# A change to a kernel

A Trainium2 kernel in Tile. Each change is traced through the code before it is run; then its result is given, and at the end why.

## The inputs

From the reference program:

~~~python
D_MODEL = 1024
BATCH = 1
SEQ = 256
DEPTH = 2
N_MIXERS = 2
ROPE_THETA = 500000.0
ROT_DIM = 16
Q_BLOCK = 128
NORM_EPS = 1e-6
NEG_INF = -1e30
DA_HEAD_DIM = 64
DA_V_DIM = 2 * DA_HEAD_DIM
DA_HEADS = D_MODEL // DA_V_DIM
NSA_HEAD_DIM = 64
NSA_HEADS = D_MODEL // NSA_HEAD_DIM
NSA_KV_GROUPS = 2
NSA_HEADS_PER_GROUP = NSA_HEADS // NSA_KV_GROUPS
NSA_CMP_BLOCK = 32
NSA_CMP_STRIDE = 16
NSA_CMP_HIDDEN = 4 * NSA_HEAD_DIM
NSA_SEL_BLOCK = 64
NSA_TOP_N = 16
NSA_WINDOW = 512
NSA_FORCE = 1e4
NSA_IN_DIM = NSA_HEADS * NSA_HEAD_DIM + 6 * NSA_KV_GROUPS * NSA_HEAD_DIM + 3 * NSA_HEADS
MOE_GROUPS = 4
MOE_EXPERTS_PER_GROUP = 8
MOE_EXPERTS = MOE_GROUPS * MOE_EXPERTS_PER_GROUP
MOE_TOP_K = 2
MOE_HIDDEN = D_MODEL // 4
HEAD_DIM = 64
D_MIX = D_MODEL
GROUP_W = D_MIX // 4
N_HEADS_A = GROUP_W // HEAD_DIM
N_HEADS_B = GROUP_W // HEAD_DIM
N_GROUPS_C = 4
N_GROUPS_D = 4
MOBA_BLOCK = 256
MOBA_TOPK = 3
QBLOCK = 128
ROPE_DIM = HEAD_DIM // 4
SGU_CHUNK = 128
D_FF = 2816
def setup_inputs(seed=0):
    out = dict(first_inputs(seed))
    for name, value in second_inputs(seed + 1).items():
        if name != "x":
            out[name + "_2"] = value
    return out
def setup_inputs(seed=0):
    import zlib
    import numpy as np
    out = dict(_drawn_inputs(seed))
    spreads = {}
    factors = {'diff_lambda': 7.032,
     'diff_subln_g': 4.088,
     'nsa_cmp_pos': 27.484,
     'nsa_cmp_b1': 31.457,
     'moe_b_group': 22.791,
     'moe_b_expert': 22.981,
     'b_forget_2': 64.0,
     'sgu_ln_g_2': 8.0,
     'sgu_ln_b_2': 31.315,
     'sgu_b_2': 3.593,
     'conv_b_2': 6.704,
     'pool_scale_2': 3.676}
    for name, (base, spread) in spreads.items():
        noise = np.random.default_rng([zlib.crc32(name.encode()), seed]).standard_normal(out[name].shape)
        drawn = base * np.exp(spread * noise) if base else spread * noise
        out[name] = __import__('jax').numpy.asarray(drawn.astype(out[name].dtype))
    for name, factor in factors.items():
        out[name] = (out[name] * factor).astype(out[name].dtype)
    return out
~~~

## The kernel

This version passes the check below. Parts that the changes do not touch are left out, as marked.

~~~python
import math
from contextlib import ExitStack
import numpy as np
import concourse.bass as bass
import concourse.tile as tile
from concourse import mybir
F32 = mybir.dt.float32
F32R = mybir.dt.float32r
BF16 = mybir.dt.bfloat16
I32 = mybir.dt.int32
AF = mybir.ActivationFunctionType
OP = mybir.AluOpType
AX = mybir.AxisListType
PSUM = bass.MemoryType.PSUM
S = 256
D = 1024
KT = D // 128
DEPTH = 2
# ... lines 19 to 21 left out
ALPHA = (2 * DEPTH) ** 0.25
DFF = 2816
NE = 32
# ... lines 25 to 34 stand in the diff
                  ("ada_b1", 48), ("nsa_cmp_pos", 32), ("ln1_g_2", 16), ("ln1_b_2", 16), ("ln2_g_2", 16), (None, 256),
                  ("conv_b_2", 88), ("ln2_b_2", 16), ("final_g", 8), ("diff_subln_g", 1), ("nsa_cmp_b1", 4),
                  ("sgu_b_2", 8), (None, 384),
                  ("conv_w_2", 264), ("pool_scale_2", 4)):
    if _name is None:
        _row = _n
        continue
# ... lines 42 to 58 stand in the diff
    cf[:, C_ID:C_ID + 128] = np.eye(128)
    cf[:, C_NEG:C_NEG + 128] = np.where(p[None, :] > p[:, None], np.float32(NEG), 0)
    cf[:, C_UINC:C_UINC + 128] = p[:, None] <= p[None, :]
    inv_freq = (np.float32(500000.0) ** (-np.arange(0, 16, 2, dtype=np.float32) / np.float32(16))).astype(np.float32)
    pos = np.arange(S, dtype=np.float32)
    ang = pos[:, None] * inv_freq[None, :]
    cos, sin = np.cos(ang).astype(np.float32), np.sin(ang).astype(np.float32)
    cs = np.stack([np.concatenate([cos, cos], 1), np.concatenate([-sin, sin], 1)], 1)
    cf[:, C_CS:C_CS + 64] = cs.reshape(2, 128, 32).transpose(1, 0, 2).reshape(128, 64)
    cf[:, C_INVF:C_INVF + 8] = inv_freq
# ... lines 69 to 77 stand in the diff
    n = np.arange(16)
    ok = (16 * n[None, None, :] + 31 <= tq[:, :, None]) & (n < 15)
    cf[:, C_CMPN:C_CMPN + 32] = np.where(ok, 0, np.float32(NEG)).reshape(128, 32)
    cf[:, C_CMPM:C_CMPM + 32] = ok.reshape(128, 32)
    cf[:, C_BLK:C_BLK + 8] = (p[:, None] // 16) == np.arange(8)[None, :]
    cf[:, C_LSEL:C_LSEL + 4] = (p[:, None] < 8) & (p[:, None] % 4 == np.arange(4)[None, :])
    t = np.arange(S)
    band = np.zeros((S, 4, S), np.float32)
    for g, win in enumerate(POOL_WINDOWS):
        cnt = np.minimum(t + 1, win).astype(np.float32)
# ... lines 88 to 93 left out
def emit(tc, A, out, dbg=None):
# ... lines 95 to 97 left out
    with ctx:
        cons = ctx.enter_context(tc.tile_pool(name="cons", bufs=1))
        wp = ctx.enter_context(tc.tile_pool(name="wp", bufs=RING))
        sp = ctx.enter_context(tc.tile_pool(name="sp", bufs=2))
        hp = ctx.enter_context(tc.tile_pool(name="hp", bufs=8))
        tp = ctx.enter_context(tc.tile_pool(name="tp", bufs=2))
        ps = ctx.enter_context(tc.tile_pool(name="ps", bufs=4, space=PSUM))
        def con(shape, name, dt=F32):
            return cons.tile(shape, dt, name=name, tag=name)
        def heap(shape, name, dt=F32):
            return hp.tile(shape, dt, name=name, tag="heap")
        def tmp(shape, name, dt=F32, bufs=None):
            n = int(np.prod(shape[1:])) * (2 if dt == BF16 else 4)
            if n > 1024:
                assert n <= 2048, (name, n)
                return tp.tile(shape, dt, name=name, tag="t2k", bufs=T2)
            if n > 384:
                return tp.tile(shape, dt, name=name, tag="t1k", bufs=T1)
            return tp.tile(shape, dt, name=name, tag=name, bufs=bufs or 2)
        def bank(shape, name, tag="ps", dt=F32):
            return ps.tile(shape, dt, name=name, tag=tag, bufs=4)
# ... lines 119 to 121 left out
        mm = nc.tensor.matmul
        def copy(o, i, eng=0):
            if eng == 0:
                act(o, i, AF.Copy)
            else:
                dve.tensor_copy(o, i)
# ... lines 128 to 130 left out
        cf = con([128, C_END], "cf")
# ... lines 132 to 157 left out
        ident = cf[:, C_ID:C_ID + 128]
        identb = con([128, 128], "identb", BF16)
        dve.tensor_copy(identb, ident)
        negb = con([128, 128], "negb", BF16)
        dve.tensor_copy(negb, cf[:, C_NEG:C_NEG + 128])
        uinc = cf[:, C_UINC:C_UINC + 128]
        ustrb = con([128, 128], "ustrb", BF16)
        dve.tensor_sub(ustrb, uinc, ident)
        onesb = con([128, 128], "onesb", BF16)
        dve.memset(onesb, 1.0)
        ones = con([128, 128], "ones")
# ... lines 169 to 175 stand in the diff
        dve.memset(epsc[:, 1:2], LN_EPS)
        vecT = con([128, N_VEC * 128], "vecT")
        def vector_columns(t):
            p = bank([128, 128], "pvec")
            nc.tensor.transpose(p, vec[:, t, :], ident)
# ... lines 181 to 184 left out
        XT = con([128, KT, S], "XT")
        for k2 in range(KT // 2):
# ... lines 187 to 192 left out
        def wload(src, shape, name="w"):
# ... lines 194 to 196 left out
        def split(w, shape):
            hi = sp.tile(shape, F32R, name="whi", tag="whi")
            lo = sp.tile(shape, F32R, name="wlo", tag="wlo")
# ... lines 200 to 205 left out
        def hilo(src, shape, name):
            hi = heap(shape, name + "h", F32R)
            lo = heap(shape, name + "l", F32R)
            return hi, lo
# ... lines 210 to 215 left out
        def proj_nat(hh, hl, W, groups, evac, fill=None):
# ... lines 217 to 233 left out
        def proj_T(hh, hl, chunk, evac, fill=None, korder=tuple(range(KT))):
# ... lines 235 to 247 left out
        modT = [con([128, 6, KT], f"modT{i}") for i in range(DEPTH)]
        cR = con([128, KT, 32], "cR")
        def cond():
# ... lines 251 to 253 left out
        def ada(i, v):
            box = []
            def step(c):
# ... lines 257 to 267 left out
                row = tmp([128, 256], "adarow")
                act(row, p, AF.Copy)
                p2 = bank([128, 2, 128], "padaT")
                for h in range(2):
                    nc.tensor.transpose(p2[:, h, :], row[:, h * 128:(h + 1) * 128], ident)
                o = modT[i][:, v, :].rearrange("p (i h) -> p i h", h=2)
                src = p2.rearrange("p h (i q) -> p i h q", q=32)[:, :, :, 0]
                bias = VC(f"ada_b{i}", v * KT, KT).rearrange("p (i h) -> p i h", h=2)
                dve.tensor_add(o, src, bias)
            return [lambda c=c: step(c) for c in range(4)]
# ... lines 278 to 297 stand in the diff
            return r
        def affine(o, x, scale, bias, on_dve):
            if on_dve:
# ... lines 301 to 325 stand in the diff
            return evac
        def rope(v, heads, cos2, sin2, eng):
            t1 = tmp([128, 8, 16], "rot1")[:, :heads, :]
            t2 = tmp([128, 8, 16], "rot2")[:, :heads, :]
            eng.tensor_mul(t2[:, :, 0:8], v[:, :, 8:16], sin2[:, None, 0:8].to_broadcast([128, heads, 8]))
            eng.tensor_mul(t2[:, :, 8:16], v[:, :, 0:8], sin2[:, None, 8:16].to_broadcast([128, heads, 8]))
            eng.tensor_mul(t1, v[:, :, 0:16], cos2[:, None, :].to_broadcast([128, heads, 16]))
# ... lines 333 to 413 left out
        def diff_attention(hh, hl, gate, fill):
# ... lines 415 to 431 left out
            def evac(b, c0, n, p):
# ... lines 433 to 439 left out
                                  qT[:, 4 * (g % 2):4 * (g % 2) + 4, :], False)
                elif b == 1 and g < 4:
                    qk_transposes(lambda j, bb: kn[:, bb, (4 * (g % 2) + j) * 128:(4 * (g % 2) + j) * 128 + 128], 4,
# ... lines 443 to 449 stand in the diff
                mask(s0, s1)
                p0, p1, r = softmax(s0, s1)
                dve.tensor_scalar(r[:, :, 1], r[:, :, 1], lamf, None, op0=OP.mult)
                for b, p in ((0, p0), (1, p1)):
                    n = 128 * b + 128
                    pool.tensor_mul(p[:, 1, :], p[:, 1, :], r[:, b, 1:2].to_broadcast([128, n]))
                    dve.scalar_tensor_tensor(p[:, 0, :], p[:, 0, :], r[:, b, 0:1], p[:, 1, :], op0=OP.mult,
                                             op1=OP.subtract)
                return p0, p1
            def head_out(h, pp):
                p0, p1 = pp
                at = transpose_p(p0[:, 0, :], p1[:, 0, :], h % 2)
                po = bank([128, S], "pov")
                c = slice(h * 128, h * 128 + 128)
                mm(po, vn[:, 0, c], at[:, 0:256], start=True, stop=False, skip_group_check=True)
                mm(po[:, 128:256], vn[:, 1, c], at[:, 256:384], start=False, stop=True, skip_group_check=True)
# ... lines 466 to 473 stand in the diff
                cur = head_scores(h)
                if prev is not None:
                    head_out(h - 1, prev)
                prev = cur
                fill(1)
            head_out(7, prev)
            g8 = tmp([128, 1], "subg")
            dve.tensor_scalar(g8, VC("diff_subln_g"), 1.0 - (0.8 - 0.6), None, op0=OP.mult)
            for q in range(2):
# ... lines 483 to 492 stand in the diff
            W = A["nsa_w_in"][0]
            qn = heap([128, 2, 8, 2, 64], "nqn")
            kv = heap([128, 2, 816], "nkv")
            KZ = heap([128, 2, 2, S], "nkz")
            pool.memset(KZ, 0.0)
            XK = heap([128, 2, 1024], "ncx")
            X = XK[:, 0].rearrange("p (j m c) -> p j m c", j=2, m=16)
# ... lines 500 to 632 left out
            def pair_out(h, pp):
                po = bank([128, S], "pov")
                at = {}
# ... lines 636 to 638 left out
                for g in range(2):
                    mm(po[64 * g:64 * g + 64, :], VB[:, g, h, :], PcT[:, g, :], start=True, stop=False,
                       skip_group_check=True)
                for br in range(2):
                    for g in range(2):
                        c = 384 + 256 * br + 64 * g
                        mm(po[64 * g:64 * g + 64, :], kv[:, 0, c:c + 64], at[g, br][:, 0:256], start=False, stop=False,
                           skip_group_check=True)
# ... lines 647 to 652 left out
            for h in range(8):
# ... lines 654 to 657 left out
                fill(2)
            def chunk(j):
                w = wp.tile([128, KT, 256], F32, name="w", tag="w")
                for g in range(2):
                    nc.sync.dma_start(w[64 * g:64 * g + 64],
                                      A["nsa_w_out"][0, 512 * g:512 * g + 512, 256 * j:256 * j + 256]
# ... lines 664 to 672 stand in the diff
            bg, be = A["moe_b_group"][i], A["moe_b_expert"][i]
            nc.sync.dma_start(br_[i][:, 0:4], bass.AP(tensor=bg.tensor, offset=bg.offset, ap=[[0, 128], [1, 4]]))
            nc.sync.dma_start(br_[i][:, 4:36], bass.AP(tensor=be.tensor, offset=be.offset, ap=[[0, 128], [1, 32]]))
        def first_of_max(o, x, w, axis_shape):
            n = axis_shape[-1]
            m = tmp([128, 2], "fm_m", bufs=6)
            dve.tensor_reduce(m, x, axis=AX.X, op=OP.max)
            e = tmp([128, 2, 8], "fm_e")[:, :, :n]
            dve.tensor_tensor(e, x, m[:, :, None].to_broadcast([128, 2, n]), op=OP.is_equal)
            dve.tensor_mul(e, e, w[:, None, :].to_broadcast([128, 2, n]))
            m2 = tmp([128, 2], "fm_m2")
# ... lines 684 to 710 stand in the diff
            gm = first_of_max(oh_g, G, cf[:, C_W4:C_W4 + 4], [4])
            eg = tmp([128, 2, 4], "eg", bufs=1)
            dve.tensor_sub(eg, G, gm[:, :, None].to_broadcast([128, 2, 4]))
            act(eg, eg, AF.Exp)
            pt = tmp([128, 2], "ptop", bufs=1)
            dve.tensor_reduce(pt, eg, axis=AX.X, op=OP.add)
            dve.reciprocal(pt, pt)
# ... lines 718 to 727 left out
            m2 = first_of_max(o2, le2, w8, [8])
# ... lines 729 to 753 left out
            pq = bank([64, 2, 32], "pcnt")
            for b in range(2):
                mm(pq[:, 0, :], onesb[:, 0:64], memb[:, b, 0, :], start=(b == 0), stop=(b == 1), skip_group_check=True)
            for b in range(2):
                mm(pq[:, 1, 0:1], memb[:, b].rearrange("p c e -> p (c e)"), onesb[:, 0:1], start=False, stop=(b == 1),
# ... lines 759 to 779 stand in the diff
            mm(pr[:, 1, :], ustrb, memb[:, 1, 0, :], start=False, stop=True, skip_group_check=True)
            rc = tmp([128, 2, 2, 32], "rc", bufs=1)
            dve.scalar_tensor_tensor(rc[:, :, 0, :], pr, 1.0, mem, op0=OP.add, op1=OP.mult)
            dve.tensor_scalar(rc[:, :, 0, :], rc[:, :, 0, :], -1.0, None, op0=OP.add)
# ... lines 784 to 790 left out
            for b in range(2):
                mm(prs[:, b].rearrange("p c e -> p (c e)"), rcT[:, b, :], Q2, start=True, stop=True,
                   skip_group_check=True)
# ... lines 794 to 797 left out
            dve.tensor_copy(rem, prs[:, :, 1, :])
            for c in range(3):
# ... lines 800 to 824 stand in the diff
                        k = 2 * k2 + kk
                        for b in range(2):
# ... lines 827 to 833 stand in the diff
                    p = bank([128, 2, 128], "pPT", dt=BF16)
                    for b in range(2):
                        nc.tensor.transpose(p[:, b, :], Pb[:, b, rows], identb)
# ... lines 837 to 844 stand in the diff
                               start=(b == 0), stop=(b == 1), skip_group_check=True)
                    cws = tmp([128, 1], "cws", bufs=4)
                    dve.tensor_reduce(cws, p, axis=AX.X, op=OP.add)
# ... lines 848 to 920 stand in the diff
        def dump(name):
            if name in dbg:
                nc.sync.dma_start(dbg[name], XT)
        def layer_norm(g, b, last=False):
            mu = bank([128, S], "pmean")
            for k in range(KT):
                mm(mu, mean1, XT[:, k, :], start=(k == 0), stop=(k == KT - 1))
# ... lines 928 to 934 stand in the diff
            for k2 in range(KT // 2):
                s = slice(2 * k2, 2 * k2 + 2)
                dve.tensor_mul(XT[:, s, :], XT[:, s, :], r[:, None, :].to_broadcast([128, 2, S]))
                for k in (2 * k2, 2 * k2 + 1):
                    affine(XT[:, k, :], XT[:, k, :], g[:, k:k + 1], b[:, k:k + 1], k % 4 == 3)
                if not last:
# ... lines 941 to 1129 left out
        def ffn(l, hh, hl):
# ... lines 1131 to 1141 left out
            def up(j):
                u = []
                for side in range(2):
                    c0 = DFF * side + 256 * j
                    w = wload(kp(Wu[:, c0:c0 + 256]), [128, KT, 256])
                    wh, wl = split(w, [128, KT, 256])
                    p = bank([128, 2, S], "pup")
                    for k in range(KT):
                        for m in range(2):
                            c = slice(m * 128, m * 128 + 128)
                            mm3(p[:, m, :], wh[:, k, c], wl[:, k, c], hh[:, k, :], hl[:, k, :],
                                k == 0 and m == 0, k == KT - 1)
                    u.append([conv(p[:, m, :], (DFF * side) // 128 + 2 * j + m, f"cv{side}{m}") for m in range(2)])
                ah = tmp([128, 2, S], "fah", F32R)
                al = tmp([128, 2, S], "fal", F32R)
                for m in range(2):
                    act(u[0][m], u[0][m], AF.Silu)
                    if j == NJ - 1 and m == 1:
                        preload(AF.Sqrt, u[0][m][:, 0:1])
                    dve.tensor_mul(u[0][m], u[0][m], u[1][m])
                    act(ah[:, m, :], u[0][m], AF.Copy)
                    dve.tensor_sub(al[:, m, :], u[0][m], ah[:, m, :])
                return ah, al
            def down(j, P):
                ah, al = P
                w = wload(kp(Wd[256 * j:256 * j + 256, :]), [128, 2, D])
                wh, wl = split(w, [128, 2, D])
                for f in range(2):
                    for m in range(KT):
                        c = slice(128 * m, 128 * m + 128)
                        mm3(acc[m // 2][:, m % 2, :], wh[:, f, c], wl[:, f, c], ah[:, f, :], al[:, f, :],
                            j == 0 and f == 0 and m % 2 == 0, j == NJ - 1 and f == 1)
            prev = None
            for j in range(NJ):
# ... lines 1176 to 1178 left out
                prev = cur
# ... lines 1180 to 1185 left out
        def fill(n):
            for _ in range(n):
                if jobs:
                    jobs.pop(0)()
        vector_columns(0)
        cond()
        jobs += ada(0, 0) + ada(0, 1)
# ... lines 1193 to 1199 stand in the diff
        for v in range(2):
            jobs += ada(1, v)
        jobs += [lambda: second_small(0)]
# ... lines 1203 to 1221 stand in the diff
            s = slice(2 * k2, 2 * k2 + 2)
            dve.tensor_mul(XT[:, s, :], XT[:, s, :], r[:, None, :].to_broadcast([128, 2, S]))
            for k in (2 * k2, 2 * k2 + 1):
                act(XT[:, k, :], XT[:, k, :], AF.Copy, scale=fg[:, k:k + 1])
            act(hh[:, s, :], XT[:, s, :], AF.Copy)
            dve.tensor_sub(hl[:, s, :], XT[:, s, :], hh[:, s, :])
        dump("d_first")
        for l in range(DEPTH):
            mixer(l, hh, hl)
            hh, hl = layer_norm(VC("ln1_g_2", l * KT, KT), VC("ln1_b_2", l * KT, KT))
            dump(f"d_mix{l}")
            ffn(l, hh, hl)
            hh, hl = layer_norm(VC("ln2_g_2", l * KT, KT), VC("ln2_b_2", l * KT, KT), last=(l == DEPTH - 1))
# ... lines 1235 to 1262 left out
~~~

## The check

Each version is built for the chip and then run in the instruction-level simulator with its race detector on. The run must end, and the outputs must be finite and agree with the reference within bounds. A version can fail by a data race, a semaphore race, a deadlock, NaN or inf, wrong values, a read of memory that it has not written, or a refusal by the build. The simulator fills memory that was never written with NaN and refuses most reads of bytes that still belong to an earlier tile. Tile gives a tile its slot at its first write; tiles of one tag take their slots in the order in which the code first writes them, while other ready work may be reordered; a deadlock over slots is found when the kernel is built.

## Change 1, to the kernel above

~~~diff
--- before.py
+++ after.py
@@ -25,10 +25,11 @@
 MAGIC = 12582912.0
 RING, T1, T2 = 7, 9, 6
 NSPLIT = 2
-SLOT_ORDER = ["w"] * RING + ["whi", "wlo"] * 2 + ["heap"] * 3
+TAIL = 12
+COND = 16
 POOL_WINDOWS = (2, 4, 8, 16)
-C_ID, C_NEG, C_UINC, C_CS, C_INVF, C_IOTA, C_W8, C_W4, C_CMPN, C_CMPM, C_BLK, C_LSEL, C_IB, C_KR, C_KC, C_EC, C_END = \
-    np.cumsum([0, 128, 128, 128, 64, 8, 256, 8, 4, 32, 32, 8, 4, 64, 32, 1, 1]).tolist()
+C_ID, C_NEG, C_UINC, C_CS, C_INVF, C_IOTA, C_W8, C_W4, C_CMPN, C_CMPM, C_BLK, C_LSEL, C_IB, C_MR, C_KR, C_MC, C_KC, C_EC, C_CAP, C_M8, C_G8, C_END = \
+    np.cumsum([0, 128, 128, 128, 64, 8, 256, 8, 4, 32, 32, 8, 4, 64, 32, 32, 1, 1, 1, 32, 8, 240]).tolist()
 VEC_ROWS = {}
 _row = 0
 for _name, _n in (("c", 8), ("ada_b0", 48), ("norm_g", 32), (None, 128),
@@ -42,17 +43,24 @@
     VEC_ROWS[_name] = _row
     _row += _n
 N_VEC = 6
-def _heavy(r):
-    return [(0, 128, r, 0)]
-def _pair(r):
-    return [(0, 64, r, 0), (64, 64, r + 1, 0)]
-def _quad(r, n=4):
-    return [(32 * i, 32, r + i, 0) for i in range(n)]
-def _mixed(r, x):
-    return [(0, 64, r, 0), (64, 32, r, 64), (96, 32, x, 0)]
-PASSES = [_heavy(0), _pair(7), _heavy(1), _quad(15), _mixed(5, 30), _pair(9), _heavy(2), _quad(19), _pair(11),
-          _mixed(6, 31), _quad(23), _heavy(3), _pair(13), _quad(27, 3), _heavy(4)]
-REST = [[(0, 128, r, 128)] for r in range(3)]
+NS = 4
+ND = NE - NS
+CAP = [128, 128, 96] + [64] * 4 + [32] * 21 + [64] * NS
+def _heavy(r, s=0):
+    return [(0, 128, r, s)]
+def _pair(r, q, s=0):
+    return [(0, 64, r, s), (64, 64, q, s)]
+def _quad(rs, s=0):
+    return [(32 * i, 32, r, s) for i, r in enumerate(rs)]
+STATIC = [_pair(ND, ND + 1), _pair(ND + 2, ND + 3)]
+PASSES = [_quad(range(24, 28)), _heavy(0), _quad(range(8, 12)), _heavy(1), _quad(range(12, 16)),
+          _pair(3, 4), _quad(range(16, 20)), _pair(5, 6), [(0, 64, 2, 0), (64, 32, 2, 64), (96, 32, 7, 0)],
+          _quad(range(20, 24))]
+REST = [[_heavy(0, 128), _heavy(1, 128), [(0, 64, 2, 96), (64, 32, 2, 160)]],
+        [_pair(3, 4, 64), [(0, 32, 5, 64), (32, 32, 6, 64), (64, 32, 7, 32), (96, 32, 8, 32)],
+         _quad(range(9, 13), 32), _quad(range(13, 15), 32)],
+        [x for e in range(ND, NE) for x in (_heavy(e, 64), [(0, 64, e, 192)])]]
+REST_RANKS = [(0, 3), (3, 15), (ND, NE)]
 def shape_constants():
     p = np.arange(128)
     cf = np.zeros((128, C_END), np.float32)
@@ -69,9 +77,15 @@
     cf[:, C_IOTA:C_IOTA + 256] = np.arange(256)
     q = np.arange(64)
     cf[:, C_IB:C_IB + 64] = np.where(p[:, None] // 32 == q[None, :] // 32, q[None, :] % 32, -1)
-    cf[:, C_KR:C_KR + 32] = 31 - np.arange(32)
-    cf[:, C_KC] = 31 - p % 32
+    e = np.arange(32)
+    cf[:, C_MR:C_MR + 32] = np.where(e < NS, 0, 32)
+    cf[:, C_KR:C_KR + 32] = np.where(e < NS, -1 - e, 31 - e)
+    cf[:, C_MC] = np.where(p % 32 < NS, 0, 32)
+    cf[:, C_KC] = np.where(p % 32 < NS, -1 - p % 32, 31 - p % 32)
     cf[:, C_EC] = p % 32
+    cf[:, C_CAP:C_CAP + 32] = CAP
+    cf[:, C_M8:C_M8 + 8] = p[:, None] % 8 == np.arange(8)[None, :]
+    cf[:, C_G8:C_G8 + 240] = np.arange(240)[None, :] == 112 + p[:, None] // 8
     cf[:, C_W8:C_W8 + 8] = 8 - np.arange(8)
     cf[:, C_W4:C_W4 + 4] = 4 - np.arange(4)
     tq = p[:, None] + np.arange(2)[None, :] * 128
@@ -169,7 +183,7 @@
         dve.memset(ones, 1.0)
         mean1 = con([128, 128], "mean1")
         dve.memset(mean1, 1.0 / D)
-        mean2 = con([128, 128], "mean2")
+        mean2 = con([128, 1], "mean2")
         dve.memset(mean2, 1.0 / 128)
         epsc = con([128, 2], "epsc")
         dve.memset(epsc[:, 0:1], EPS)
@@ -278,20 +292,22 @@
         def preload(func, after):
             d = tmp([128, 1], "preload")
             act(d, after, func, scale=0.0, bias=epsc[:, 0:1])
-        def rstd_of(src, eps_col, mean):
+        def rstd_cols(src, eps_col):
             sq = heap([128, KT, S], "sq")
-            p = bank([128, S], "pss")
+            p = bank([128, 2], "pss")
             for k2 in range(KT // 2):
                 act(sq[:, 2 * k2:2 * k2 + 2, :], src[:, 2 * k2:2 * k2 + 2, :], AF.Square)
                 for k in (2 * k2, 2 * k2 + 1):
-                    mm(p, mean, sq[:, k, :], start=(k == 0), stop=(k == KT - 1))
-            sd = tmp([128, S], "sd")
+                    for b in range(2):
+                        mm(p[:, b:b + 1], sq[:, k, 128 * b:128 * b + 128], mean1[:, 0:1], start=(k == 0 and b == 0),
+                           stop=(k == KT - 1), skip_group_check=True)
+            sd = tmp([128, 2], "sd")
             act(sd, p, AF.Sqrt, bias=epsc[:, eps_col:eps_col + 1])
-            pt = bank([128, 2, 32], "psd")
-            for b in range(2):
-                nc.tensor.transpose(pt[:, b, :], sd[0:32, b * 128:(b + 1) * 128], ident[0:32, 0:32])
             rt = tmp([128, 2], "rt")
-            dve.reciprocal(rt, pt[:, :, 0])
+            dve.reciprocal(rt, sd)
+            return rt
+        def rstd_of(src, eps_col):
+            rt = rstd_cols(src, eps_col)
             r = bank([128, S], "prs")
             for b in range(2):
                 nc.tensor.transpose(r[:, b * 128:(b + 1) * 128], rt[:, b:b + 1].to_broadcast([128, 128]), ident)
@@ -301,25 +317,23 @@
                 dve.tensor_scalar(o, x, scale, bias, op0=OP.mult, op1=OP.add)
             else:
                 act(o, x, AF.Identity, scale=scale, bias=bias)
-        def mod_norm(i, which, want_f32):
-            r = rstd_of(XT, 0, mean1)
+        def mod_scale(i, which):
             a = tmp([128, KT], "nscale")
             dve.scalar_tensor_tensor(a, modT[i][:, 3 * which + 1, :], 1.0, VC("norm_g", (2 * i + which) * KT, KT),
                                      op0=OP.add, op1=OP.mult)
-            sh = modT[i][:, 3 * which, :]
+            return a
+        def mod_norm(i):
+            a = mod_scale(i, 0)
+            sh = modT[i][:, 0, :]
+            r = rstd_of(XT, 0)
             h = heap([128, KT, S], "h")
-            hh = hl = None
-            if not want_f32:
-                hh, hl = hilo(None, [128, KT, S], "h")
-            for k2 in range(KT // 2):
-                s = slice(2 * k2, 2 * k2 + 2)
-                dve.tensor_mul(h[:, s, :], XT[:, s, :], r[:, None, :].to_broadcast([128, 2, S]))
-                for k in (2 * k2, 2 * k2 + 1):
-                    affine(h[:, k, :], h[:, k, :], a[:, k:k + 1], sh[:, k:k + 1], k % 4 == 3)
-                if not want_f32:
-                    act(hh[:, s, :], h[:, s, :], AF.Copy)
-                    dve.tensor_sub(hl[:, s, :], h[:, s, :], hh[:, s, :])
-            return h if want_f32 else (hh, hl)
+            hh, hl = hilo(None, [128, KT, S], "h")
+            for k in range(KT):
+                dve.scalar_tensor_tensor(h[:, k, :], XT[:, k, :], a[:, k:k + 1], r, op0=OP.mult, op1=OP.mult)
+                act(hh[:, k, :], h[:, k, :], AF.Identity, bias=sh[:, k:k + 1])
+                dve.scalar_tensor_tensor(hl[:, k, :], h[:, k, :], sh[:, k:k + 1], hh[:, k, :], op0=OP.add,
+                                         op1=OP.subtract)
+            return hh, hl
         def add_gated(gate):
             def evac(m, p):
                 dve.scalar_tensor_tensor(XT[:, m, :], p, gate[:, m:m + 1], XT[:, m, :], op0=OP.mult, op1=OP.add)
@@ -443,7 +457,7 @@
                                   lambda j: kz[g % 2][:, j:j + 2, :, :], True)
             proj_nat(hh, hl, W, [(512 * g, 512) for g in range(6)], evac, fill)
             oT = heap([128, 8, S], "doT")
-            ss = heap([128, 8, S], "dss")
+            ss = tmp([128, 8, 2], "dss", bufs=1)
             oh, ol = hilo(None, [128, 8, S], "do")
             def head_scores(h):
                 s0, s1 = scores(qT[:, h, :], kz[h // 4][:, h % 4, :, :], "acc")
@@ -466,8 +480,10 @@
                 copy(oT[:, h, :], po, 0)
                 sq = tmp([128, S], "dsq")
                 act(sq, po, AF.Square)
-                p2 = bank([128, S], "pdss")
-                mm(p2, mean2, sq, start=True, stop=True)
+                p2 = bank([128, 2], "pdss")
+                for b in range(2):
+                    mm(p2[:, b:b + 1], sq[:, 128 * b:128 * b + 128], mean2, start=(b == 0), stop=True,
+                       skip_group_check=True)
                 dve.tensor_copy(ss[:, h, :], p2)
             prev = None
             for h in range(8):
@@ -483,10 +499,16 @@
                 s = slice(4 * q, 4 * q + 4)
                 act(ss[:, s, :], ss[:, s, :], AF.Sqrt, bias=epsc[:, 0:1])
                 dve.reciprocal(ss[:, s, :], ss[:, s, :])
-                dve.tensor_mul(oT[:, s, :], oT[:, s, :], ss[:, s, :])
-                dve.tensor_scalar(oT[:, s, :], oT[:, s, :], g8, None, op0=OP.mult)
-                act(oh[:, s, :], oT[:, s, :], AF.Copy)
-                dve.tensor_sub(ol[:, s, :], oT[:, s, :], oh[:, s, :])
+                for h in range(4 * q, 4 * q + 4, 2):
+                    p = bank([128, 2, S], "pdr")
+                    for hh_ in range(2):
+                        for b in range(2):
+                            nc.tensor.transpose(p[:, hh_, 128 * b:128 * b + 128],
+                                                ss[:, h + hh_, b:b + 1].to_broadcast([128, 128]), ident)
+                    t = slice(h, h + 2)
+                    dve.scalar_tensor_tensor(oT[:, t, :], oT[:, t, :], g8, p, op0=OP.mult, op1=OP.mult)
+                    act(oh[:, t, :], oT[:, t, :], AF.Copy)
+                    dve.tensor_sub(ol[:, t, :], oT[:, t, :], oh[:, t, :])
             Wo = A["diff_w_out"][0]
             proj_T(oh, ol, lambda j: wload(kp(Wo[:, 256 * j:256 * j + 256]), [128, KT, 256]), add_gated(gate), fill)
         def nsa_attention(hh, hl, gate, fill):
@@ -664,9 +686,10 @@
                                       .rearrange("(h d) f -> d h f", d=64))
                 return w
             proj_T(oh, ol, chunk, add_gated(gate))
-        wr = [con([128, KT, 36], f"wr{i}") for i in range(DEPTH)]
-        br_ = [con([128, 36], f"br{i}") for i in range(DEPTH)]
+        wr, br_ = {}, {}
         def router_loads(i):
+            wr[i] = con([128, KT, 36], "wr")
+            br_[i] = con([128, 36], "br")
             nc.sync.dma_start(wr[i][:, :, 0:4], kp(A["moe_w_group"][i]))
             for g in range(4):
                 nc.sync.dma_start(wr[i][:, :, 4 + 8 * g:12 + 8 * g], kp(A["moe_w_expert"][i, g]))
@@ -684,27 +707,50 @@
             dve.tensor_reduce(m2, e, axis=AX.X, op=OP.max)
             dve.tensor_tensor(o, e, m2[:, :, None].to_broadcast([128, 2, n]), op=OP.is_equal)
             return m
-        def moe(i, hT, gate, fill):
-            pl = bank([128, S], "plg")
+        def eload(name, i, r, kt, n, tag, src):
+            w = {"w": wp, "whi": sp, "wlo": sp, "heap": hp}[tag].tile([128, kt, n], F32, name="w", tag=tag)
+            return w, src.rearrange("e (p k) f -> p (e k) f", k=kt)
+        def static_loads(i):
+            ws = {}
+            order = ["w"] * RING + ["heap"] * 3
+            keys = [(nm, e) for P in STATIC for nm in ("gate", "up") for _, _, e, _ in P]
+            keys += [("down", e) for P in STATIC for _, _, e, _ in P]
+            for tag, (nm, r) in zip(order, keys):
+                e = r - ND
+                w, src = eload(nm, i, r, *((2, D) if nm == "down" else (KT, 256)), tag, A["moe_w_" + nm][i, e:e + 1])
+                nc.sync.dma_start(w, src)
+                ws[nm, r] = w
+            return ws
+        def moe(i, gate, fill):
+            fill(99)
+            statics = static_loads(i)
+            a = mod_scale(i, 1)
+            sh = modT[i][:, 3, :]
+            B8 = tmp([128, KT, 2, 8], "B8", bufs=1)
+            for c, v in ((0, a), (1, sh)):
+                dve.tensor_mul(B8[:, :, c, :], v[:, :, None].to_broadcast([128, KT, 8]),
+                               cf[:, None, C_M8:C_M8 + 8].to_broadcast([128, KT, 8]))
+            pa = bank([128, 2, 8], "pa2")
             for k in range(KT):
-                mm(pl[0:36, :], wr[i][:, k, :], hT[:, k, :], start=(k == 0), stop=(k == KT - 1))
-            lgT = tmp([36, S], "lgT", bufs=1)
-            act(lgT, pl[0:36, :], AF.Copy)
-            pl2 = bank([128, 2, 36], "plg2")
+                mm(pa, cf[:, C_G8 + 112 - 16 * k:C_G8 + 240 - 16 * k], B8[:, k], start=(k == 0), stop=(k == KT - 1))
+            as2 = tmp([128, 2, 8], "as2", bufs=1)
+            dve.tensor_copy(as2, pa)
+            wra = tmp([128, KT, 36], "wra", bufs=1)
+            dve.tensor_mul(wra, wr[i], a[:, :, None].to_broadcast([128, KT, 36]))
+            pb = bank([128, 36], "plb")
+            for k in range(KT):
+                mm(pb, sh[:, k:k + 1].to_broadcast([128, 128]), wr[i][:, k, :], start=(k == 0), stop=(k == KT - 1))
+            lgb = tmp([128, 36], "lgb", bufs=1)
+            dve.tensor_add(lgb, pb, br_[i])
+            pl = bank([128, 2, 36], "plg")
+            for k in range(KT):
+                for b in range(2):
+                    mm(pl[:, b, :], XT[:, k, 128 * b:128 * b + 128], wra[:, k, :], start=(k == 0 and b == 0),
+                       stop=(k == KT - 1), skip_group_check=True)
+            rt = rstd_cols(XT, 0)
+            lg = tmp([128, 2, 36], "lg", bufs=1)
             for b in range(2):
-                nc.tensor.transpose(pl2[:, b, :], lgT[:, b * 128:(b + 1) * 128], ident[0:36, 0:36])
-            lg = tmp([128, 2, 36], "lg", bufs=1)
-            dve.tensor_add(lg, pl2, br_[i][:, None, :].to_broadcast([128, 2, 36]))
-            hn = [heap([128, 2, D], f"hn{s}", F32R) for s in "hl"]
-            for b in range(2):
-                for c in range(2):
-                    p = bank([128, 512], "phn")
-                    for q in range(4):
-                        nc.tensor.transpose(p[:, q * 128:(q + 1) * 128], hT[:, 4 * c + q, b * 128:(b + 1) * 128], ident)
-                    pv = p.rearrange("t (p k) -> t k p", k=KT)
-                    hv = [x[:, b, :].rearrange("t (k p) -> t k p", k=KT)[:, :, 64 * c:64 * c + 64] for x in hn]
-                    act(hv[0], pv, AF.Copy)
-                    dve.tensor_sub(hv[1], pv, hv[0])
+                dve.scalar_tensor_tensor(lg[:, b, :], pl[:, b, :], rt[:, b:b + 1], lgb, op0=OP.mult, op1=OP.add)
             G = lg[:, :, 0:4]
             E = lg[:, :, 4:36].rearrange("p b (g e) -> p b g e", e=8)
             oh_g = tmp([128, 2, 4], "ohg", bufs=1)
@@ -759,21 +805,30 @@
                    skip_group_check=True)
             krow = tmp([64, 32], "krow", bufs=1)
             kcol = tmp([64, 1], "kcol", bufs=1)
-            dve.scalar_tensor_tensor(krow, pq[:, 0, :], 32.0, cf[0:64, C_KR:C_KR + 32], op0=OP.mult, op1=OP.add)
-            dve.scalar_tensor_tensor(kcol, pq[:, 1, 0:1], 32.0, cf[0:64, C_KC:C_KC + 1], op0=OP.mult, op1=OP.add)
-            cnt = tmp([64, 1], "cnt", bufs=1)
-            dve.tensor_reduce(cnt, pq[:, 0, :], axis=AX.X, op=OP.max)
-            cnti = tmp([64, 1], "cnti", I32, bufs=1)
-            dve.tensor_copy(cnti, cnt)
+            ec = tmp([64, 2], "ec", bufs=1)
+            dve.tensor_mul(krow, pq[:, 0, :], cf[0:64, C_MR:C_MR + 32])
+            dve.tensor_scalar(kcol, pq[:, 1, 0:1], cf[0:64, C_MC:C_MC + 1], cf[0:64, C_KC:C_KC + 1], op0=OP.mult,
+                              op1=OP.add)
+            dve.tensor_add(krow, krow, cf[0:64, C_KR:C_KR + 32])
+            dve.tensor_copy(ec[:, 0:1], pq[:, 1, 0:1])
             dve.tensor_scalar(krow, krow, kcol, None, op0=OP.is_gt)
             erank = tmp([64, 1], "erank", bufs=1)
             dve.tensor_reduce(erank, krow, axis=AX.X, op=OP.add)
             Q2 = tmp([64, 64], "Q2", bufs=1)
             dve.tensor_scalar(Q2, cf[0:64, C_IB:C_IB + 64], erank, None, op0=OP.is_equal)
-            pid = bank([1, 32], "pid")
-            mm(pid, cf[0:64, C_EC:C_EC + 1], Q2[:, 0:32], start=True, stop=True)
-            ids = tmp([1, 32], "ids", I32, bufs=1)
+            pid = bank([1, 2, 32], "pid")
+            mm(pid[:, 0, :], cf[0:64, C_EC:C_EC + 1], Q2[:, 0:32], start=True, stop=True, skip_group_check=True)
+            mm(pid[:, 1, :], ec[:, 0:1], Q2[:, 0:32], start=False, stop=True, skip_group_check=True)
+            ids = tmp([1, 2, 32], "ids", I32, bufs=1)
             dve.tensor_copy(ids, pid)
+            short = tmp([1, 32], "short", bufs=1)
+            dve.tensor_sub(short, pid[:, 1, :], cf[0:1, C_CAP:C_CAP + 32])
+            over = tmp([1, 4], "over", bufs=1)
+            for c, (lo, hi) in enumerate([(0, NE)] + REST_RANKS):
+                dve.tensor_reduce(over[:, c:c + 1], short[:, lo:hi], axis=AX.X, op=OP.max)
+            overi = tmp([1, 4], "overi", I32, bufs=1)
+            dve.tensor_scalar(over, over, 0.0, None, op0=OP.max)
+            dve.tensor_copy(overi, over)
             pr = bank([128, 2, 32], "prank")
             mm(pr[:, 0, :], ustrb, memb[:, 0, 0, :], start=True, stop=True, skip_group_check=True)
             mm(pr[:, 1, :], onesb, memb[:, 0, 0, :], start=False, stop=False, skip_group_check=True)
@@ -800,25 +855,38 @@
                 dve.tensor_copy(c3[:, :, :, c], rem)
                 if c < 2:
                     dve.tensor_sub(rem, rem, c3[:, :, :, c])
-            fill(99)
+            hn = [heap([128, 2, D], f"hn{s}", F32R) for s in "hl"]
+            for b in range(2):
+                for c in range(2):
+                    p = bank([128, 512], "phn")
+                    for q in range(4):
+                        nc.tensor.transpose(p[:, q * 128:(q + 1) * 128], XT[:, 4 * c + q, b * 128:(b + 1) * 128], ident)
+                    pv = p.rearrange("t (p k) -> t k p", k=KT)
+                    hv = [x[:, b, :].rearrange("t (k p) -> t k p", k=KT)[:, :, 64 * c:64 * c + 64] for x in hn]
+                    act(hv[0], pv, AF.Copy, scale=rt[:, b:b + 1])
+                    dve.scalar_tensor_tensor(hv[1], pv, rt[:, b:b + 1], hv[0], op0=OP.mult, op1=OP.subtract)
             acc = [bank([128, 2, S], "acc", "acc") for _ in range(4)]
             iota = cf[:, C_IOTA:C_IOTA + 256]
-            def expert(r):
-                return nc.values_load(ids[0:1, r:r + 1], engines=[mybir.EngineType.SP], min_val=0, max_val=NE - 1,
-                                      skip_runtime_bounds_check_because="a place in a permutation of the experts")
-            def prep(passes):
+            started = [False]
+            def reg(c, r, engine):
+                return nc.values_load(ids[0:1, c, r:r + 1], engines=[engine], min_val=0, max_val=(NE - 1, S)[c],
+                                      skip_runtime_bounds_check_because="a place in a permutation of the experts, or a"
+                                      " number of tokens")
+            def covered(blocks):
+                return max(row + M for row, M, _, _ in blocks)
+            def prep(passes, tag="heap"):
                 n = 128 * len(passes)
                 Pb = tmp([128, 2, 256], "Pb", BF16)
                 for i, blocks in enumerate(passes):
-                    if len(blocks) == 3 and blocks[0][1] == 32:
-                        dve.memset(Pb[:, :, 128 * i + 96:128 * i + 128], 0.0)
+                    if covered(blocks) < 128:
+                        dve.memset(Pb[:, :, 128 * i + covered(blocks):128 * i + 128], 0.0)
                     for row, M, r, s0 in blocks:
                         for b in range(2):
                             dve.tensor_scalar(Pb[:, b, 128 * i + row:128 * i + row + M], iota[:, s0:s0 + M],
                                               rk[:, b, r:r + 1], None, op0=OP.is_equal)
                 Pr = tmp([128, 2, 256], "Pr", F32R)
                 act(Pr[:, :, 0:n], Pb[:, :, 0:n], AF.Copy)
-                hg = heap([128, KT, 256], "hg")
+                hg = {"heap": hp, "whi": sp}[tag].tile([128, KT, 256], F32, name="hg", tag=tag)
                 for k2 in range(KT // 2):
                     p = bank([128, 2, 256], "pg")
                     for kk in range(2):
@@ -827,7 +895,9 @@
                             for part in range(2):
                                 mm(p[:, kk, 0:n], hn[part][:, b, k * 128:(k + 1) * 128], Pr[:, b, 0:n],
                                    start=(b == 0 and part == 0), stop=(b == 1 and part == 1), skip_group_check=True)
-                    copy(hg[:, 2 * k2:2 * k2 + 2, 0:n], p[:, :, 0:n], k2 % 2)
+                    for kk in range(2):
+                        k = 2 * k2 + kk
+                        affine(hg[:, k, 0:n], p[:, kk, 0:n], as2[:, 0, k:k + 1], as2[:, 1, k:k + 1], kk == 1)
                 res = []
                 for i, blocks in enumerate(passes):
                     rows = slice(128 * i, 128 * i + 128)
@@ -837,8 +907,8 @@
                     t = tmp([128, S], "PT", F32R)
                     act(t, p.rearrange("p b s -> p (b s)"), AF.Copy)
                     p = bank([128, 3], "pcw")
-                    if len(blocks) == 3 and blocks[0][1] == 32:
-                        dve.memset(p[96:128], 0.0)
+                    if covered(blocks) < 128:
+                        dve.memset(p, 0.0)
                     for b in range(2):
                         for row, M, r, s0 in blocks:
                             mm(p[row:row + M, :], Pb[:, b, 128 * i + row:128 * i + row + M], c3[:, b, r, :],
@@ -848,73 +918,137 @@
                     res.append((blocks, hg[:, :, rows], t, cws))
                 return res
             slot = [0]
-            def eload(name, r, kt, n):
-                tag = SLOT_ORDER[slot[0] % len(SLOT_ORDER)]
+            order = ["whi", "wlo"] * 2 + ["w"] * RING + ["heap"] * 3
+            def load(nm, r):
+                if (nm, r) in statics:
+                    return statics[nm, r]
+                left = 3 * NE - len(statics) - slot[0]
+                tag = order[slot[0] % len(order)] if left > TAIL else "w"
                 slot[0] += 1
-                w = {"w": wp, "whi": sp, "wlo": sp, "heap": hp}[tag].tile([128, kt, n], F32, name="w", tag=tag)
-                nc.sync.dma_start(w, A[name][i, bass.ds(expert(r), 1)].rearrange("e (p k) f -> p (e k) f", k=kt))
+                SP = mybir.EngineType.SP
+                name = "moe_w_" + nm
+                kt, n = (2, D) if nm == "down" else (KT, 256)
+                e = bass.ds(reg(0, r, SP), 1) if r < ND else slice(r - ND, r - ND + 1)
+                w, src = eload(nm, i, r, kt, n, tag, A[name][i, e])
+                if COND <= r < ND:
+                    nc.sync.dma_start(w, src, cond=reg(1, r, SP) > 0)
+                else:
+                    nc.sync.dma_start(w, src)
                 return w
+            def experts(blocks):
+                return list(dict.fromkeys(b[2] for b in blocks))
+            def glu(P, p):
+                blocks, hg, PT, cws = P
+                sg = tmp([128, 256], "sg")
+                act(sg, p[:, 0, :], AF.Silu)
+                a = tmp([128, 2, 128], "aa")
+                dve.scalar_tensor_tensor(a.rearrange("r f p -> r p f"), sg.rearrange("r (p f) -> r p f", f=2), cws,
+                                         p[:, 1, :].rearrange("r (p f) -> r p f", f=2), op0=OP.mult, op1=OP.mult)
+                return blocks, a, PT
             def up(P):
-                blocks, hg, PT, cws = P
-                rs = list(dict.fromkeys(b[2] for b in blocks))
+                blocks, hg = P[:2]
                 p = bank([128, 2, 256], "pgu")
-                if len(blocks) == 3 and blocks[0][1] == 32:
-                    dve.memset(p[96:128], 0.0)
-                w = [{r: eload("moe_w_" + nm, r, KT, 256) for r in rs} for nm in ("gate", "up")]
+                if covered(blocks) < 128:
+                    dve.memset(p, 0.0)
+                w = [{r: load(nm, r) for r in experts(blocks)} for nm in ("gate", "up")]
                 for g in range(2):
                     for k in range(KT):
                         for row, M, r, s0 in blocks:
                             mm(p[row:row + M, g, :], hg[:, k, row:row + M], w[g][r][:, k, :],
                                start=(g == 0 and k == 0), stop=(k == KT - 1), skip_group_check=True)
-                sg = tmp([128, 256], "sg")
-                act(sg, p[:, 0, :], AF.Silu)
-                a = tmp([128, 2, 128], "aa")
-                dve.scalar_tensor_tensor(a.rearrange("r f p -> r p f"), sg.rearrange("r (p f) -> r p f", f=2), cws,
-                                         p[:, 1, :].rearrange("r (p f) -> r p f", f=2), op0=OP.mult, op1=OP.mult)
-                return blocks, rs, a, PT
-            def down(P, first, last):
-                blocks, rs, a, PT = P
-                if last:
-                    preload(AF.Sqrt, a[:, 0, 0:1])
-                wd = {r: eload("moe_w_down", r, 2, D) for r in rs}
+                return glu(P, p)
+            def scatter(p, dh, PT, last):
+                yh = tmp([128, 512], "yh", F32R)
+                yl = tmp([128, 512], "yl", F32R)
+                act(yh, p, AF.Copy)
+                dve.tensor_sub(yl, p, yh)
+                for mq in range(4):
+                    m = 4 * dh + mq
+                    c = slice(128 * mq, 128 * mq + 128)
+                    mm(acc[m // 2][:, m % 2, :], yl[:, c], PT, start=(not started[0] and m % 2 == 0), stop=False,
+                       skip_group_check=True)
+                    mm(acc[m // 2][:, m % 2, :], yh[:, c], PT, start=False, stop=last, skip_group_check=True)
+                started[0] = started[0] or dh == 1
+            def hidden_T(a):
                 pa = bank([128, 2, 128], "paT")
                 for f in range(2):
                     nc.tensor.transpose(pa[:, f, :], a[:, f, :], ident)
                 aT = tmp([128, 2, 128], "aT")
                 dve.tensor_copy(aT, pa)
+                return aT
+            def down(P, last):
+                blocks, a, PT = P
+                if last:
+                    preload(AF.Sqrt, a[:, 0, 0:1])
+                wd = {r: load("down", r) for r in experts(blocks)}
+                aT = hidden_T(a)
                 for dh in range(2):
                     p = bank([128, 512], "py")
-                    if len(blocks) == 3 and blocks[0][1] == 32:
-                        dve.memset(p[96:128], 0.0)
+                    if covered(blocks) < 128:
+                        dve.memset(p, 0.0)
                     for f in range(2):
                         for row, M, r, s0 in blocks:
                             mm(p[row:row + M, :], aT[:, f, row:row + M], wd[r][:, f, 512 * dh:512 * dh + 512],
                                start=(f == 0), stop=(f == 1), skip_group_check=True)
-                    yh = tmp([128, 512], "yh", F32R)
-                    yl = tmp([128, 512], "yl", F32R)
-                    act(yh, p, AF.Copy)
-                    dve.tensor_sub(yl, p, yh)
-                    for mq in range(4):
-                        m = 4 * dh + mq
-                        c = slice(128 * mq, 128 * mq + 128)
-                        mm(acc[m // 2][:, m % 2, :], yl[:, c], PT, start=(first and m % 2 == 0), stop=False,
-                           skip_group_check=True)
-                        mm(acc[m // 2][:, m % 2, :], yh[:, c], PT, start=False, stop=last, skip_group_check=True)
-            P = prep(PASSES[0:2])
+                    scatter(p, dh, PT, last)
+            def rest(blocks):
+                P = prep([blocks], "whi")[0]
+                hg = P[1]
+                def rload(nm, r):
+                    kt, n = (2, D) if nm == "down" else (KT, 256)
+                    e = r - ND if r >= ND else bass.ds(reg(0, r, mybir.EngineType.Pool), 1)
+                    src = A["moe_w_" + nm][i, e:e + 1] if r >= ND else A["moe_w_" + nm][i, e]
+                    w, src = eload(nm, i, r, kt, n, "wlo", src)
+                    pool.dma_start(w, src)
+                    return w
+                p = bank([128, 2, 256], "pgu")
+                if covered(blocks) < 128:
+                    dve.memset(p, 0.0)
+                for g, nm in enumerate(("gate", "up")):
+                    for e in experts(blocks):
+                        w = rload(nm, e)
+                        for row, M, r, s0 in blocks:
+                            for k in range(KT if r == e else 0):
+                                mm(p[row:row + M, g, :], hg[:, k, row:row + M], w[:, k, :],
+                                   start=(g == 0 and k == 0), stop=(k == KT - 1), skip_group_check=True)
+                _, a, PT = glu(P, p)
+                aT = hidden_T(a)
+                py = [bank([128, 512], "py") for _ in range(2)]
+                if covered(blocks) < 128:
+                    for p in py:
+                        dve.memset(p, 0.0)
+                for e in experts(blocks):
+                    w = rload("down", e)
+                    for row, M, r, s0 in blocks:
+                        for dh in range(2 if r == e else 0):
+                            for f in range(2):
+                                mm(py[dh][row:row + M, :], aT[:, f, row:row + M], w[:, f, 512 * dh:512 * dh + 512],
+                                   start=(f == 0), stop=(f == 1), skip_group_check=True)
+                for dh in range(2):
+                    scatter(py[dh], dh, PT, False)
+            def flag(c):
+                return nc.values_load(overi[0:1, c:c + 1], min_val=0, max_val=S,
+                                      skip_runtime_bounds_check_because="a number of tokens")
+            for m2 in range(4):
+                mm(acc[m2], identb, ustrb[:, 0:1].to_broadcast([128, 512]), start=True, stop=False,
+                   skip_group_check=True)
+            started[0] = True
+            with tc.If(flag(0) > 0):
+                for c, group in enumerate(REST):
+                    with tc.If(flag(c + 1) > 0):
+                        for blocks in group:
+                            rest(blocks)
+            todo = STATIC + PASSES
+            P = prep(todo[0:2])
             prev = None
-            for j in range(len(PASSES)):
+            for j in range(len(todo)):
                 cur = up(P.pop(0))
-                if not P:
-                    P = prep(PASSES[j + 1:j + 3]) if j + 1 < len(PASSES) else []
+                if not P and j + 1 < len(todo):
+                    P = prep(todo[j + 1:j + 3])
                 if prev is not None:
-                    down(prev, j == 1, False)
+                    down(prev, False)
                 prev = cur
-            down(prev, False, True)
-            most = nc.values_load(cnti[0:1, 0:1], min_val=0, max_val=S,
-                                  skip_runtime_bounds_check_because="a count of tokens, at most 256")
-            with tc.If(most > 128):
-                for blocks in REST:
-                    down(up(prep([blocks])[0]), False, True)
+            down(prev, True)
             ev = add_gated(gate)
             for m in range(KT):
                 ev(m, acc[m // 2][:, m % 2, :])
@@ -928,7 +1062,7 @@
             for k2 in range(KT // 2):
                 s = slice(2 * k2, 2 * k2 + 2)
                 dve.tensor_sub(XT[:, s, :], XT[:, s, :], mu[:, None, :].to_broadcast([128, 2, S]))
-            r = rstd_of(XT, 1, mean1)
+            r = rstd_of(XT, 1)
             hh = hl = None
             if not last:
                 hh, hl = hilo(None, [128, KT, S], "f")
@@ -1193,7 +1327,7 @@
         fill(99)
         rope_tables()
         late_vectors()
-        h = mod_norm(0, 0, False)
+        h = mod_norm(0)
         jobs += [lambda: [vector_columns(t) for t in range(1, N_VEC)]]
         for v in (2, 3, 4, 5):
             jobs += ada(0, v)
@@ -1203,19 +1337,17 @@
         router_loads(0)
         diff_attention(*h, modT[0][:, 2, :], fill)
         dump("d_diff")
-        hT = mod_norm(0, 1, True)
-        moe(0, hT, modT[0][:, 5, :], fill)
+        moe(0, modT[0][:, 5, :], fill)
         dump("d_moe0")
-        h = mod_norm(1, 0, False)
+        h = mod_norm(1)
         router_loads(1)
         for v in range(2, 6):
             jobs += ada(1, v)
         nsa_attention(*h, modT[1][:, 2, :], fill)
         dump("d_nsa")
-        hT = mod_norm(1, 1, True)
-        moe(1, hT, modT[1][:, 5, :], fill)
+        moe(1, modT[1][:, 5, :], fill)
         dump("d_moe1")
-        r = rstd_of(XT, 0, mean1)
+        r = rstd_of(XT, 0)
         hh, hl = hilo(None, [128, KT, S], "f")
         fg = VC("final_g", 0, KT)
         for k2 in range(KT // 2):
~~~

### Trace

1. Hunks in order.
 - Constants: `SLOT_ORDER` goes; `TAIL`, `COND` and the `cf` fields MR, MC, CAP, M8, G8 come.
 - `NS=4`, `ND=28`, `CAP`, `STATIC`, `PASSES`, `REST` are new tables.
 - `mean2` becomes [128,1].
 - `rstd_cols` puts statistics into a [128,2] bank; `rstd_of` transposes them back.
 - `mod_norm` is fused, with `r` read from PSUM.
 - Diff: `ss` is [128,8,2], with transposes to the `pdr` bank.
 - Router: `wr`/`br` share a `cons` slot over both layers.
 - MoE: static loads, folded scale and shift, `hn` from XT, a new rank key, `ids` [1,2,32], `overi`, a conditional DMA, acc zeroed by matmul, and nested `tc.If` before the main passes.

2. `C_*` names: 22 names against 22 numbers. G8 is 240 wide; slices run from 112-16k to 240-16k, so k=0 gives 112:240 and k=7 gives 0:128. All are inside.

3. Is the feature order of `as2` right? `B8[p,k,c,j]` is v[p,k] where p%8=j. The G8 slice is one where m = 16k + p//8. Natural feature d=128k+p has d//8 = 16k+p//8 = m and d%8 = j, so `as2[m,c,j]` is v[8m+j]. The weights load as `(p k)` with k=8, and `hn` is reordered `"t (p k) -> t k p"`, so both hold feature 8p+k. They agree. B8 is 512 B (t1k) and wra 1152 B (t2k); both are short-lived.

4. `rstd_cols`: k=0,b=0 has start and clears the bank's bits in all four quadrants. k=0,b=1 has no start, finds column 1 clear and overwrites. k=1..7 add. The PSUM page describes this idiom for disjoint columns, and TensorE keeps matmuls in program order. The two columns hold the token means for both halves; sqrt and reciprocal follow. `rt.to_broadcast` transposed gives a row of token values on every partition, as before. `pl` uses the same pattern.

5. Router algebra: `wra` = wr·a, `lgb` = sh·wr + br, `lg` = pl·rt + lgb. This equals the logits of (x·rt·a + sh). `sh[:,k:k+1].to_broadcast` as stationary operand gives the same sum on all 128 rows. modT planes 3 and 4 must exist: `fill(99)` stands first in `moe`, so `ada(i,3)` and `ada(i,4)` are emitted before `mod_scale`. `wr[1]` is first written by `router_loads(1)`, after moe(0)'s last reader in program order; one slot serves both.

6. `mod_norm`: h = XT·a·r, hh = h+sh rounded, hl = (h+sh)-hh. One PSUM tensor input per Vector instruction, which is legal. The diff `scalar_tensor_tensor` takes oT from SBUF and p from PSUM; p [128,2,256] fp32 is exactly 2 KiB. Each transpose overwrites its own 128 columns. `ss` at [token, head, b] comes from `sq` stationary against mean2's column of 1/128; correct.

7. Ranks: for e<4 the key is -1-e, otherwise 32·count+31-e, at least 0. Static expert e therefore ranks 28+e, matching `r - ND`. Keys are distinct and exact in fp32. `pid[:,1,:]` follows a start matmul with start=False on clear columns, so it overwrites. `ec` partitions 0..31 meet Q2's nonzero rows there, so row 1 holds counts by rank.

8. Does every token have a place? There are 512 assignments. Rank 2 holds at most 170; main covers 0..96 and rest reaches 192. Rank 3 holds at most 128: 64+64. Rank 5 at most 85: reaches 96. Rank 7 at most 64. Rank 14 at most 34, reaches 64. Rank 15 at most 32, its capacity. Ranks 0 and 1 reach 256, static experts 64, 192, 256. `REST_RANKS` covers every rank that can exceed its cap. `overi` is at most 224, under its stated maximum.

9. PSUM rows of partial passes: `covered` gives 96, 64 or 128, and memsets precede the matmuls. The Pb tail is zeroed too. In pgu a start at g=0,k=0 clears only that block's quadrants; every block starts and ends on a multiple of 32. g=1 then overwrites. Uncovered rows keep zero; their hg is sh, cws is 0, and a becomes 0.

10. acc: `ustrb[:,0:1]` is uinc minus identity in column 0: 1-1 at p=0, 0-0 below. It is all zeros, so acc starts at zero with bits set, whether the If runs or not; later matmuls add with start=False. The output view is [128,2,256] against a [128,512] operand: 512 elements each. Whether the builder demands equal dims is not printed.

11. Slots. Statics: zip of 10 tags takes gate/up of 28..31 and down 28, 29: seven `w`, three `heap`. Heap then holds 3 statics, sq (freed), two hn, one hg, then a second hg at j=1: 7 of 8. j=2 loads 8: whi, wlo, whi, wlo, four w; the w slots were freed by up at j=0 and 1. Middle windows of 8 hold at most 7 w and 3 heap. Nonstatic loads: 86. The last up takes indices 72..79: 72 whi, 73 wlo, then six w of 7. The final downs take 80..85 as w, after up's readers. No cycle appears.

12. rest: hg in whi, weights in two wlo slots, one in use per expert; pgu is freed by glu, paT by aT, then two py. That fits 4 banks. Both tags are free when the If starts, since statics use only w and heap. t1k at the busiest: four PT, two aa, Pb or aT, inside 9.

13. Conditional load: `cond=reg(1, r, SP) > 0` for ranks 16..27. With a zero count the DMA moves nothing, yet up reads w. Can NaN enter? The slots whi, wlo, w and heap were all used earlier, so stale bytes are likely finite; hg rows are sh, silu is finite, cws is 0, thus a is 0 and the down product is 0. Arithmetic closes. Whether the simulator counts a skipped DMA as taking the bytes from the earlier tile is not shown by the printed lines. This stays open and is the main exposure.

14. `hn` reads XT after routing; XT changes only in `ev` at the end. rt stays live with no second "rt" tile in between. Pool issues its DMAs in `rest` with its own register; source and tile are fp32, and the wlo wait is generated. The `cf` growth is offset by mean2 and the shared wr.

15. Weighing: no certain fault was met. The riskiest access is the matmul reading `w[g][r]` after a skipped load, closed arithmetically by cws being zero; a refusal there would be G. Second is the acc shape in the build. A pass is the forecast.

Verdict before the run: it passes the check (chance of passing: 69 in 100).

### Result

The version read memory that it had not written, or went out of bounds.

~~~text
RuntimeError: Attempt to read data for sbuf tensor w_4605 (id: 555) accessed memory that's potentially conflicting with
  - wlo_1670 (line 213, 
~~~

## Trying a fix

Step 13 left this open. `w_4605` is likely a weight of ranks 24 to 27 in a `wlo` slot; its skipped load left the bytes to `wlo_1670`. The message is cut there. A repair must write every conditionally loaded tile first, keeping `cond`.

~~~diff
--- before.py
+++ after.py
@@ -932,4 +932,5 @@
                 w, src = eload(nm, i, r, kt, n, tag, A[name][i, e])
                 if COND <= r < ND:
+                    pool.memset(w, 0.0)
                     nc.sync.dma_start(w, src, cond=reg(1, r, SP) > 0)
                 else:
~~~

The memset is the unconditional first write, so the tile owns its bytes whether or not the load runs, and an empty expert multiplies zeros. Tile orders the load behind it. Slot counts stay the same; the new risk is Pool waiting for a slot inside an ordering that SP alone held before. The writes follow the code's order and no matmul that frees a slot needs a later memset, so a cycle is unlikely. Chance of passing: 83 in 100.

The patched version passed the check.

The run bears out that the conditionally loaded tiles lacked a sure write; whether the `rest` passes ran is not shown, and the patched version was not run on a chip. The patch cures the fault: a skipped expert now multiplies zeros, and `cond` stays. Each of the 36 conditional loads per `moe` call now waits for a Pool memset, even when the expert has tokens.

## Why change 1 failed

The check text decides: most reads of bytes that still belong to an earlier tile are refused, this one too, whatever factor is applied later. Before the change `eload` issued `nc.sync.dma_start(w, ...)` without a condition, so each new tile was written before its matmuls read it.

On a chip those bytes look like finite leftovers, and `cws` of 0 makes the rows of `a` zero, so only the checker objects (not run).

The trace in hindsight. Step 13 reached the place and left it open. With "stale bytes are likely finite" it closed the arithmetic but not the question of ownership, which the check text settles: a skipped DMA writes nothing, so the bytes still belong to the earlier tile.

Step 11 had already recounted that j=2 loads "whi, wlo, whi, wlo, four w". Setting those slots beside `_quad(range(24, 28))` and `COND = 16` shows conditional loads as the first users of slots last held by other tiles.

Step 15 then forecast a pass, calling the read closed arithmetically while the ownership question of step 13 was still open.

The acc shape doubt of steps 10 and 15 is answered by the run: the patched version keeps those lines and passed.

To carry over. Where a change makes a DMA conditional but leaves its consumer unconditional, take the skipped case and find an earlier write that runs in that case and covers the bytes read, to the same tile object and not merely to the same slot. A zero factor downstream does not make the read legal under this check.
